# A change to a kernel

A Trainium2 kernel in raw Bass. Each change is traced through the code before it is run; then its result is given, and at the end why.

## The inputs

From the reference program:

~~~python
D_MODEL = 1024
BATCH = 1
SEQ = 256
DEPTH = 2
N_MIXERS = 4
N_META = 16
Q_BLOCK = 128
EPS = 1e-6
POOL_WINDOWS = (2, 4, 8, 16)
N_POOL_GROUPS = len(POOL_WINDOWS)
POOL_GROUP = D_MODEL // N_POOL_GROUPS
N_HEADS = 16
HEAD_DIM = D_MODEL // N_HEADS
MLA_HEADS = 16
MLA_Q_RANK = 384
MLA_KV_RANK = 256
MLA_NOPE = 64
MLA_ROPE = 32
MLA_V = 64
ROPE_THETA = 10000.0
D_FF = ((-(-8 * D_MODEL // 3) + 255) // 256) * 256
DEPTH_2 = 1
GRID_W = 64
CTX_LEN = 256
HEAD_DIM_2 = 64
NA_HEADS = 8
NA_WIDTH = NA_HEADS * HEAD_DIM_2
NA_WIN_H = 8
NA_WIN_W = 16
HY_WIDTH = D_MODEL // 2
HY_ORDER = 2
HY_SHORT = 3
HY_EMB = 33
HY_BANDS = (HY_EMB - 1) // 2
HY_FFN = 64
HY_FAST_DECAY = 0.3
HY_SLOW_DECAY = 1.5
HY_TARGET = 1e-2
HY_FILTER_SCALE = 0.008
HY_PROJ = (HY_ORDER + 1) * HY_WIDTH
FFN_HIDDEN = -(-(8 * D_MODEL) // (3 * 256)) * 256
N_MOD = 6
RMS_EPS = 1e-6
NEG_INF = -1e30
IN_WIDTH = 3 * NA_WIDTH + HY_PROJ + 2 * D_MODEL
_drawn_inputs = setup_inputs
def setup_inputs(seed=0):
    out = dict(first_inputs(seed))
    for name, value in second_inputs(seed + 1).items():
        if name != "x":
            out[name + "_2"] = value
    return out
def setup_inputs(seed=0):
    import zlib
    import numpy as np
    out = dict(_drawn_inputs(seed))
    spreads = {}
    factors = {'norm_mix': 2.685,
     'norm_ffn': 3.273,
     'pool_scale': 3.194,
     'final_norm': 2.719,
     'norm1_g_2': 8.0,
     'norm2_g_2': 31.6,
     'na_rpb_2': 64.0,
     'hy_conv_b_2': 8.0,
     'hy_sin_freq_2': 8.0,
     'final_g_2': 7.871}
    for name, (base, spread) in spreads.items():
        noise = np.random.default_rng([zlib.crc32(name.encode()), seed]).standard_normal(out[name].shape)
        drawn = base * np.exp(spread * noise) if base else spread * noise
        out[name] = __import__('jax').numpy.asarray(drawn.astype(out[name].dtype))
    for name, factor in factors.items():
        out[name] = (out[name] * factor).astype(out[name].dtype)
    return out
~~~

## The kernel

This version passes the check below. Parts that the changes do not touch are left out, as marked.

~~~python
from contextlib import ExitStack
import numpy as np
import concourse.bass as bass
from concourse import mybir
ACT = mybir.ActivationFunctionType
ALU = mybir.AluOpType
F32 = mybir.dt.float32
F32R = mybir.dt.float32r
BF16 = mybir.dt.bfloat16
LNEXP, SILU, EXPT = "natural_log_exp_and_others", "silu_and_others", "exp_and_others"
WARM = 20
LINES, STILL, MOVING, UNDER = 8, 2, 1, 0
# ... lines 13 to 15 left out
        self.sem, self.n, self.at = sem, 0, {}
# ... lines 17 to 19 left out
    def then_inc(self, signal, *moments, by=1):
        signal.n += by
        for m in moments:
            if self.inst is None:
                assert m not in signal.at, m
                signal.at[m] = signal.n
            assert signal.at[m] == signal.n, m
        if self.inst is not None:
            self.inst.then_inc(signal.sem, by)
class Engine:
    def __init__(self, e=None):
        self.e, self.seen, self.loaded = e, {}, None
        self.next_half, self.over, self.spent = 0, set(), 0
    def wait_ge(self, signal, moment):
        if self.e is None:
            return
        value = signal.at[moment]
        if self.seen.get(id(signal), 0) < value:
            self.e.wait_ge(signal.sem, value)
            self.seen[id(signal)] = value
# ... lines 40 to 44 left out
    def act(self, out, src, func, **kw):
        return Issued(self.e and self.e.activation(out, src, func, **kw))
    def tt(self, out, a, b, op):
        return Issued(self.e and self.e.tensor_tensor(out, a, b, op))
    def stt(self, out, in0, scalar, in1, op0, op1):
        return Issued(self.e and self.e.scalar_tensor_tensor(out=out, in0=in0, scalar=scalar, in1=in1, op0=op0, op1=op1))
    def ts(self, out, src, s1, s2, op0, op1=None):
        if op1 is None:
            return Issued(self.e and self.e.tensor_scalar(out, src, s1, s2, op0=op0))
        return Issued(self.e and self.e.tensor_scalar(out, src, s1, s2, op0=op0, op1=op1))
# ... lines 55 to 62 left out
    def mm(self, out, stat, mov, start, stop):
        return Issued(self.e and self.e.matmul(out, stat, mov, start=start, stop=stop))
    def tr(self, out, src, ident):
        return Issued(self.e and self.e.transpose(out, src, ident))
# ... lines 67 to 109 left out
class Stream:
# ... lines 111 to 154 left out
    def spent(self, name):
        return (self.base[name] + self.tiles[name]) // 8
    def slots(self):
        first, last = self.half_of(("gate", 0)), self.half_of(("out", 0))
        order = list(range(6))
        self.slot, self.before, holds = {}, {}, {}
# ... lines 161 to 190 left out
class Kernel:
# ... lines 192 to 194 left out
        self.S = {n: Signal(self.ctx.enter_context(nc.semaphore(n))) for n in SIGNALS}
        self.W = Stream()
# ... lines 197 to 199 left out
    def at(self, name, off, cols, dt=F32, parts=128):
        self.names += 1
        self.off[name] = off
        return self.nc.alloc_sbuf_tensor_at(f"{name}_{self.names}", [parts, cols], dt, offset=self.sb0 + off)
# ... lines 204 to 214 left out
    def line(self, off, r):
        a = (self.sb0 + off + 63) // 64
        return 64 * (a + (r - a) % LINES) - self.sb0
# ... lines 218 to 228 left out
        self.ident = self.cst[:, NCOLS:NCOLS + 128]
# ... lines 230 to 232 left out
        self.r0_off = o
# ... lines 234 to 237 left out
        self.small = put("small", 128)
# ... lines 239 to 251 left out
        self.ps = [self.ctx.enter_context(nc.psum_tensor(f"ps{i}", [128, 512], F32)) for i in range(8)]
# ... lines 253 to 308 left out
        before = self.W.raw_before[x]
# ... lines 310 to 344 left out
        src, load = self.source(use)
# ... lines 346 to 352 left out
    def casts(self, A, spent, most=None):
        W = self.W
# ... lines 355 to 361 left out
    def rest(self, E, use, signal):
        src, load = self.source(use)
        s = self.W.slot[use]
        E.wait_ge(self.S["w_hi"], use)
        E.tt(self.wl[s][:, :], src, self.wh[s][:, :].bitcast(F32), ALU.subtract).then_inc(signal, use)
    def rests(self, V, spent, late=False, most=None):
        W = self.W
        if late:
            V.spent, spent = spent, V.spent
        V.spent = max(V.spent, spent)
        end = W.halves if most is None else min(W.halves, V.next_half + most)
        while V.next_half < end:
            b = W.before[("half", V.next_half)]
            if b is not None and not (b[1] < spent if b[0] == "half" else b in V.over):
                break
            h = V.next_half
            if not self.on_pool(h):
                self.rest(V, ("half", h), self.S["w_lo"])
            V.next_half += 1
    def project(self, P, name, out, xh, xl, tile, lo=0, hi=None, wide=False):
        W = self.W
# ... lines 383 to 404 left out
    def memory_sb(self):
# ... lines 406 to 413 left out
        self.sk_ = [[area(f"k{n}{i}", T1, F32R, line=MOVING) for n in "hl"] for i in range(2)]
# ... lines 415 to 421 left out
        at = self.area(self.w0 + 12 * T1, self.w1)
        self.as_ = [at(f"a{i}", T1) for i in range(4)]
    def memory_context(self):
        put = self.area(self.line(self.w1, MOVING), self.w_tail)
        self.ada.append(self.cb[:, 1024:2048])
        self.CH, self.CL = put("ch", 2048, F32R), put("cl", 2048, F32R)
        self.ada += [self.at(f"ada{2 + i}", self.line(self.w1, MOVING) + 4096 * i, 1024)[:, :] for i in range(3)]
# ... lines 429 to 437 left out
    def memory_second(self):
# ... lines 439 to 443 left out
        w = self.area(self.w0 + 12 * T1, self.w1)
        self.rope, self.tmp = w("rope", 640), [w(f"tmp{i}", 256) for i in range(4)]
        w = self.area(self.w1, self.sb_end)
        nat = lambda i: (w(f"nath{i}", 512, F32R, line=UNDER), w(f"natl{i}", 512, F32R))
        self.nat = [nat(0), nat(1)]
        self.QQ = [tuple(w(f"nq{n}{i}", 256, F32R, line=STILL) for n in ("h", "l", "rh", "rl")) for i in range(2)]
        self.BB = [w(f"bias{i}", 512) for i in range(3)]
# ... lines 451 to 456 stand in the diff
        self.dftf = self.at("dftf", self.off["tmp4"], 512)
        self.khv = self.KH[:, :].rearrange("p (k c) -> p k c", k=4)
        self.klv = self.KL[:, :].rearrange("p (k c) -> p k c", k=4)
        self.vhv = self.VH[:, :].rearrange("p (k c) -> p k c", k=4)
        self.vlv = self.VL[:, :].rearrange("p (k c) -> p k c", k=4)
    def memory_tail(self):
        hb = self.area(self.h0, self.w0)
# ... lines 464 to 469 left out
        o = self.line(self.r0_off, STILL)
        self.FH, self.FL = self.at("fh", o, 512, F32R), self.at("fl", o + 2048, 512, F32R)
        self.GH, self.GL = self.at("gh", self.off["bias0"], 512, F32R), self.at("gl", self.off["s2"], 512, F32R)
        self.ksh = self.at("ksh", self.off["bias1"], 1024)
        z = self.line(self.off["nqh0"] - 64, MOVING)
# ... lines 475 to 481 left out
        put = self.area(self.line(self.w1, MOVING), self.sb_end)
# ... lines 483 to 493 left out
    def norm_square(self, A, N, d, t0, n, prev, table=None):
        S, x = self.S, self.x_tile(d, t0, n)
# ... lines 496 to 507 left out
        S = self.S
# ... lines 509 to 513 left out
        S = self.S
        ps = self.claim(P, 7, (S["norm_v"], ("u", N)))[:, :n]
# ... lines 516 to 520 left out
    def rsqrt_act(self, A, N, ps, n, prev):
        S, (a, b, c) = self.S, self.rt
# ... lines 523 to 526 left out
        A.act(a[:, :n], ps, ACT.Ln, bias=self.small[:, 96:97]).then_inc(S["norm_a"], ("ln", N))
        A.wait_ge(S["norm_a"], ("ln", N))
        A.act(b[:, :n], a[:, :n], ACT.Exp, scale=-0.5).then_inc(S["norm_a"], ("exp", N))
    def rsqrt_dve(self, V, N, R, ps, n):
        S, (a, b, c) = self.S, self.rt
# ... lines 532 to 536 left out
        V.ts(a[:, :n], c[:, :n], -0.5, 1.5, ALU.mult, ALU.add).then_inc(S["norm_v"], ("w", N))
# ... lines 538 to 540 left out
        A.act(self.xh(d, stride), self.x_tile(d, t0, n), ACT.Copy, scale=scale).then_inc(
            self.S["norm_a"], ("xh", N, d))
    def norm_lo(self, V, N, d, t0, n, scale, stride):
        V.wait_ge(self.S["norm_a"], ("xh", N, d))
        V.stt(self.xl(d, stride), self.x_tile(d, t0, n), scale, self.xh(d, stride).bitcast(F32), ALU.mult,
              ALU.subtract).then_inc(self.S["norm_v"], ("xl", N, d))
    def xl_ready(self, N):
        return lambda t: (self.S["norm_v"], ("xl", N, t))
    def add_x(self, V, N, d, t0, n, src, name, scale=None):
        S, x = self.S, self.x_tile(d, t0, n)
# ... lines 551 to 556 left out
        S = self.S
# ... lines 558 to 565 left out
        S = self.S
# ... lines 567 to 582 left out
    def start_dve(self, V):
        S, sm, X = self.S, self.small, self.X
# ... lines 585 to 600 left out
        V.ts(t, ss, 1.0 / 1024, 1e-6, ALU.mult, ALU.add).then_inc(S["st_v"], ("n0",))
# ... lines 602 to 607 left out
        V.ts(u, t, -0.5, 1.5, ALU.mult, ALU.add).then_inc(S["st_v"], ("n3",))
        V.wait_ge(S["st_v"], ("n3",))
        V.tt(sm[0:96, 84:87], u, y, ALU.mult).then_inc(S["st_v"], ("r",))
        for k in (0, 1):
            for j in range(3):
# ... lines 613 to 616 left out
                V.stt(self.al[j][:, c], self.xtok[j][:, c], sm[0:ROWS[j], 84 + j:85 + j],
                      self.ah[j][:, c].bitcast(F32), ALU.mult, ALU.subtract).then_inc(S["st_v"], ("al", k, j))
# ... lines 619 to 627 left out
        def low(d):
            V.wait_ge(S["st_a"], ("xh", d))
            V.stt(self.xl(d, T1), self.ps[POOLED[d]][:, :T1], sm[:, 88 + d:89 + d], self.xh(d, T1).bitcast(F32),
                  ALU.mult, ALU.subtract).then_inc(S["st_v"], ("xl", d))
# ... lines 632 to 654 left out
        S = self.S
# ... lines 656 to 658 left out
        S, n = self.S, 2 * T1
# ... lines 660 to 665 left out
        S = self.S
        ps = self.claim(P, 7, (S["norm_v"], ("u", "f0")))[:, :T1]
# ... lines 668 to 680 left out
        S, sm = self.S, self.small
# ... lines 682 to 733 left out
        S = self.S
# ... lines 735 to 762 left out
    def up_group(self, P, L, N, n, f, i, lo=0, hi=None):
        S, name = self.S, ("up", L, f, i)
# ... lines 765 to 769 left out
    def up_act(self, A, L, n, f, between=None):
        S, (g, u, hf) = self.S, self.fr[f % 2]
# ... lines 772 to 783 left out
        S = self.S
# ... lines 785 to 790 left out
    def up_dve(self, V, L, N, R, n, f, between=None, out=False):
        S, (g, u, hf) = self.S, self.fr[f % 2]
# ... lines 793 to 808 left out
        V.tt(self.H[L][1][:, s], hf[:, :n], self.H[L][0][:, s].bitcast(F32), ALU.subtract).then_inc(
            S["ffn_v"], ("hl", L, f))
    def down_group(self, P, L, N, n, d):
        S, name = self.S, ("down", L, d)
# ... lines 813 to 815 left out
    def first_pe(self, P):
        self.ring, self.banks = 0, (6, 3, 4, 0)
        up = lambda f, i, lo=0, hi=None: self.up_group(P, 0, "f0", T1, f, i, lo, hi)
        first = [(0, 0), (0, 1), (1, 0), (1, 1)]
# ... lines 820 to 844 left out
    def first_act(self, A):
        S = self.S
# ... lines 847 to 856 left out
        for f in range(FT):
            if f in (1, 5):
                self.mlp_act(A, f // 5)
            if f == 2:
                A.wait_ge(S["ld_cst"], ("load",))
                A.act(self.identb[:, :], self.ident, ACT.Copy).then_inc(S["st_a"], ("identb",))
# ... lines 863 to 880 left out
    def first_dve(self, V):
# ... lines 882 to 895 left out
        first = [(0, 0), (0, 1), (1, 0), (1, 1)]
# ... lines 897 to 912 left out
        S = self.S
# ... lines 914 to 930 left out
        S = self.S
# ... lines 932 to 938 left out
    def mlp_dve(self, V, layer, k):
        S, arg, tt, kk = self.S, self.farg, self.ftt, self.fkk
# ... lines 941 to 960 left out
        S = self.S
# ... lines 962 to 969 left out
    def mlp_rest(self, V):
        S = self.S
        V.wait_ge(S["filt_a"], ("hst",))
        V.tt(self.hst[64:128, :], self.hid[:, :], self.hst[0:64, :].bitcast(F32), ALU.subtract).then_inc(
# ... lines 974 to 977 left out
        S, W = self.S, self.W
# ... lines 979 to 981 left out
        for tt in (0, 1):
# ... lines 983 to 990 left out
        S, dc, c = self.S, self.decay[:, 512 * tt:512 * (tt + 1)], COLS["hy_m"] + tt
        before = (n, 0) if tt else (n - 1, 1)
# ... lines 993 to 1007 left out
    def taps_parts(self, V, n, tt):
        S, ev = self.S, self.even(tt)
# ... lines 1010 to 1016 left out
        V.tt(self.tf[:, :], self.tf[:, :], self.tg[:, :], ALU.subtract).then_inc(S["filt_v"], ("od", n, tt))
    def taps_low(self, V, n, tt):
        S, (hs, hl, ds, dl) = self.S, self.hsd
        s = slice(512 * tt, 512 * (tt + 1))
        V.wait_ge(S["filt_a"], ("hs", n, tt))
        V.tt(hl[:, s], self.even(tt)[:, :], hs[:, s].bitcast(F32), ALU.subtract).then_inc(S["filt_v"], ("hl", n, tt))
        V.wait_ge(S["filt_v"], ("od", n, tt))
        V.wait_ge(S["filt_a"], ("ds", n, tt))
        V.tt(dl[:, s], self.tf[:, :], ds[:, s].bitcast(F32), ALU.subtract).then_inc(S["filt_v"], ("dl", n, tt))
    def taps_act(self, A, n, tt):
        S, (hs, hl, ds, dl) = self.S, self.hsd
# ... lines 1028 to 1035 left out
        S = self.S
# ... lines 1037 to 1046 left out
        S = self.S
# ... lines 1048 to 1052 left out
        S = self.S
# ... lines 1054 to 1061 left out
        S = self.S
# ... lines 1063 to 1067 left out
        S = self.S
# ... lines 1069 to 1072 left out
        S, b = self.S, ADA_BUF[m]
        before = [i for i in range(m) if ADA_BUF[i] == b]
# ... lines 1075 to 1087 left out
    def ada_dve(self, V, name, place=0):
        S = self.S
        for m, part in ADA.get(name + (place,), ()):
# ... lines 1091 to 1095 left out
            elif part == 0:
                V.wait_ge(S["ada_a"], ("silu",))
                V.wait_ge(S[f"ld_at{b}"], ("ada", m))
                V.ttr(self.junk[:, :], w, self.cb[:, 0:1024], 1.0, 0.0, ALU.mult, ALU.add,
                      self.mod[:, m:m + 1]).then_inc(S["ada_v"], ("first", m))
            else:
                V.wait_ge(S["ada_v"], ("first", m))
# ... lines 1103 to 1105 left out
        S = self.S
# ... lines 1107 to 1110 left out
    def q_pe(self, P, p, lo=0, hi=None):
# ... lines 1112 to 1115 left out
    def kv_pe(self, P, k, p, lo=0, hi=None):
# ... lines 1117 to 1121 left out
        S, f = self.S, self.vf[p % 2]
# ... lines 1123 to 1133 left out
        S = self.S
# ... lines 1135 to 1148 left out
        S, a = self.S, self.as_[2 * h + qt]
# ... lines 1150 to 1163 left out
        S, out = self.S, self.ps[7][:, 256:512]
# ... lines 1165 to 1181 left out
    def sbo_pe(self, P, d, lo=0, hi=None):
        S = self.S
# ... lines 1184 to 1244 left out
        S = self.S
# ... lines 1246 to 1258 left out
        S, W = self.S, self.W
# ... lines 1260 to 1376 left out
    def sb_dve(self, V):
        S, W, R = self.S, self.W, self.R[0]
# ... lines 1379 to 1385 left out
        def ql(p, k):
# ... lines 1387 to 1390 left out
            V.tt(l[s, c], self.qf[p % 2][s, :], h[s, c].bitcast(F32), ALU.subtract).then_inc(S["sb_v"], ("ql", p, k))
# ... lines 1392 to 1398 left out
        def kl(p):
# ... lines 1400 to 1402 left out
            V.tt(l[:, :], self.kf[p % 2][:, :], h[:, :].bitcast(F32), ALU.subtract).then_inc(S["sb_v"], ("kl", p))
        def vl(p):
# ... lines 1405 to 1407 left out
            V.tt(self.pad(l), b[0:120, 0:256].rearrange("p (t k c) -> p t k c", t=2, k=2), self.pad(h).bitcast(F32),
                 ALU.subtract).then_inc(S["sb_v"], ("vl", p))
            for k in (0, 1):
                s, c = slice(32 * k, 32 * k + 32), slice(64 * k, 64 * k + 64)
                V.tt(tl[s, c], b[s, 256 + 64 * k:320 + 64 * k], th[s, c].bitcast(F32), ALU.subtract).then_inc(
# ... lines 1413 to 1427 left out
        def kept(p, h, qt):
            z, c, _ = part(p, h, qt)
            V.wait_ge(S["sb_v"], ("d2", p, h, qt))
            V.tt(c, z, c, ALU.subtract).then_inc(S["sb_v"], ("d3", p, h, qt))
        def atl(p, h):
            ah, al = self.sat[(2 * p + h) % 3]
            V.wait_ge(S["sb_a"], ("ath", p, h))
            V.tt(al[:, 128:512], self.ps[5 + h][0:120, 128:512], ah[:, 128:512].bitcast(F32), ALU.subtract).then_inc(
                S["sb_v"], ("atl", p, h))
        def ttl(p):
            th, tl = self.stail[p % 2]
            V.wait_ge(S["sb_a"], ("tth", p))
            V.tt(tl[:, :], self.ps[7][0:64, 0:TR], th[:, :].bitcast(F32), ALU.subtract).then_inc(
                S["sb_v"], ("ttl", p))
        def ol(p):
            c = slice(TR * p, TR * (p + 1))
            V.wait_ge(S["sb_a"], ("oh", p))
            V.tt(self.OL[:, c], self.ps[7][:, 256:512], self.OH[:, c].bitcast(F32), ALU.subtract).then_inc(
# ... lines 1446 to 1490 left out
    def layer1_pe(self, P):
        S = self.S
        up = lambda f, i, lo=0, hi=None: self.up_group(P, 1, "f1", TR, f, i, lo, hi)
        self.ring, self.banks = 0, (1, 2, 4, 3, 0)
        first = [(0, 0), (0, 1), (1, 0), (1, 1)]
# ... lines 1496 to 1512 left out
        S = self.S
        self.norm_sum(P, "x", TR)
        ps = self.claim(P, 5, (S["norm_v"], ("m",)))[:, :TR]
# ... lines 1516 to 1520 left out
        S, W = self.S, self.W
# ... lines 1522 to 1539 left out
        S, x = self.S, self.x_tile(d, M0, TR)
# ... lines 1541 to 1545 left out
        S = self.S
# ... lines 1547 to 1553 left out
        S = self.S
# ... lines 1555 to 1558 left out
    def ctx_dve(self, V, d):
        S = self.S
# ... lines 1561 to 1565 left out
        V.stt(t[:, :], self.ctxf[:, s], self.small[:, 8 + d:9 + d], self.crc[:, :], ALU.mult, ALU.mult).then_inc(
            S["ctx_v"], ("t", d))
    def ctx_lo(self, V, d):
        S, s = self.S, slice(TR * d, TR * (d + 1))
        V.wait_ge(S["ctx_a"], ("hi", d))
        V.stt(self.CL[:, s], self.ctmp[d % 2][:, :], self.mod[:, 48 + d:49 + d], self.CH[:, s].bitcast(F32), ALU.add,
              ALU.subtract).then_inc(S["ctx_v"], ("lo", d))
    def layer1_dve(self, V):
        S, W = self.S, self.W
# ... lines 1575 to 1580 left out
        for d in range(DT):
# ... lines 1582 to 1586 left out
            if d == 6:
                self.ada_bias(V, 47, (16, 32))
                self.gains(V, 16, (32, "g2_2", 16))
                V.ts(self.small[:, 24:32], self.mod[:, 16:24], 0.5, None, ALU.mult).then_inc(S["mod_v"], ("gains",))
# ... lines 1591 to 1600 left out
        S, m, s = self.S, self.mod, self.small
# ... lines 1602 to 1606 left out
        S = self.S
# ... lines 1608 to 1620 left out
    def key_ctx_pe(self, P, k):
        S, W = self.S, self.W
# ... lines 1623 to 1632 left out
        o.then_inc(S["na_p"], ("kc", k))
# ... lines 1634 to 1637 left out
    def perm_pe(self, P, kind, k):
        S = self.S
# ... lines 1640 to 1643 left out
        P.mm(b[:, :TR], self.rope[:, 512:640], f[:, :], True, True).then_inc(S["na_p"], ("perm", kind, k))
    def rot_f(self, kind, k):
        return self.tmp[3 * (k % 2) if kind == "k" else 0]
    def value_pe(self, P, c, side):
        S, W = self.S, self.W
# ... lines 1649 to 1652 left out
        for tt in (0, 1):
            i = 2 * side + tt
            bank = self.claim(P, 3 + i, (S["na_v"], ("vl", i))) if c == 0 else self.ps[3 + i]
            for j in (0, 1):
                k = 2 * c + j
                ts, ws = slice(128 * tt, 128 * (tt + 1)), slice(512 * j, 512 * (j + 1))
                P.wait_ge(*((S["ctx_v"], ("lo", k)) if side else (S["norm_v"], ("xl", "h", k))))
                P.mm(bank[:, :], ah[k][:, ts], self.wh[s][:, ws], k == 0, False)
                P.mm(bank[:, :], al[k][:, ts], self.wh[s][:, ws], False, False)
                o = P.mm(bank[:, :], ah[k][:, ts], self.wl[s][:, ws], False, k == 7)
            if c == 3 and not (side == 0 and tt == 1):
                o.then_inc(S["na_p"], ("v", i))
        if side == 0:
            o.then_inc(S["proj"], ("half", h))
    def query_pe(self, P, p):
        b = self.next_bank(P, ("nq", p), (self.S["na_a"], ("qf", p)))
        xh, xl = self.xs(TR)
        self.project(P, ("nq", p), b[:, :TR], xh, xl, self.xl_ready("h"))
    def hy_pe(self, P, c):
        b = self.next_bank(P, ("hy", c), (self.S["hy_v"], ("u2", c)))
        xh, xl = self.xs(TR)
        self.project(P, ("hy", c), b[:, :TR], xh, xl, self.xl_ready("h"))
    def hy_turn(self, P, c):
        S, t = self.S, self.tmp[3 + c % 2]
        b = self.next_bank(P, ("hyt", c), (S["hy_a"], ("z", c)))
        P.wait_ge(S["hy_v"], ("u2", c))
        P.tr(b[:, 0:128], t[:, 0:256:2], self.ident)
        P.tr(b[:, 128:256], t[:, 1:256:2], self.ident).then_inc(S["hy_p"], ("tr", c))
    def na_scores(self, P, p, h, qt):
        S, kk = self.S, 4 * p + 2 * h + qt
        uh, ul, rh, rl = self.QQ[h]
        bank, qc = self.claim(P, 3 + qt, (S["na_v"], ("min", kk))), slice(128 * qt, 128 * (qt + 1))
# ... lines 1685 to 1687 left out
        P.wait_ge(S["na_v"], ("qrl", p, h))
# ... lines 1689 to 1691 left out
            P.mm(bank[:, c], a[:, qc], self.klv[:, p, c], False, False)
            o = P.mm(bank[:, c], b[:, qc], self.khv[:, p, c], False, True)
        o.then_inc(S["na_p"], ("s", kk))
    def na_turn(self, P, p, h, qt):
        S, kk, hd = self.S, 4 * p + 2 * h + qt, 2 * p + h
        if qt == 0:
            self.claim(P, 5, (S["na_v"], ("atl", hd, 0)))
            self.claim(P, 6, (S["na_v"], ("atl", hd, 1)))
# ... lines 1700 to 1706 stand in the diff
        out = self.claim(P, 7, (S["na_v"], ("ol", hd)))[0:64, 0:256]
        vc = slice(64 * hd, 64 * (hd + 1))
        P.wait_ge(S["na_v"], ("vl", 3))
        for i in (0, 1):
            ah, al = self.nat[(2 * hd + i) % 3]
            P.wait_ge(S["na_v"], ("atl", hd, i))
            for j in (0, 1):
                kt, c = 2 * i + j, slice(256 * j, 256 * (j + 1))
                P.mm(out, self.vhv[:, kt, vc], ah[:, c], kt == 0, False)
                P.mm(out, self.vhv[:, kt, vc], al[:, c], False, False)
                o = P.mm(out, self.vlv[:, kt, vc], ah[:, c], False, kt == 3)
        o.then_inc(S["na_p"], ("av", hd))
# ... lines 1719 to 1765 left out
    def second_act(self, A):
        S, W = self.S, self.W
        first = W.half_of(("nk", 0))
        def kch(k):
            A.wait_ge(S["na_p"], ("kc", k))
# ... lines 1771 to 1787 left out
        def vh(i):
            A.wait_ge(*((S["proj"], ("half", first + 7)) if i == 1 else (S["na_p"], ("v", i))))
            A.act(self.vhv[:, i, :], self.ps[3 + i][:, :], ACT.Copy).then_inc(S["na_a"], ("vh", i))
        def qf(p):
# ... lines 1792 to 1795 left out
            A.wait_ge(S["proj"], ("nq", p))
            A.act(self.tmp[0][:, :], self.ps[self.bank[("nq", p)]][:, :TR], ACT.Copy, scale=ISQ).then_inc(
                S["na_a"], ("qf", p))
        def quh(p, h):
            s = slice(64 * h, 64 * h + 64)
            if p:
                A.wait_ge(S["na_p"], ("s", 4 * p - 3 + 2 * h))
# ... lines 1803 to 1809 left out
        def conv(c):
            t = self.G2[:, 256 * (c - 8):256 * (c - 7)] if c >= 8 else self.tmp[3 + c % 2][:, :]
            if 1 < c < 8:
                A.wait_ge(S["hy_p"], ("tr", c - 2))
            A.wait_ge(S["proj"], ("hy", c))
            A.act(t, self.ps[self.bank[("hy", c)]][:, :TR], ACT.Identity, bias=self.col("conv_b", c),
                  scale=self.col("conv_w", 12 + c)).then_inc(S["hy_a"], ("u", c))
        def turned(c):
            dst = (self.Z if c < 4 else self.G1)[:, :].rearrange("p (t c) -> p t c", t=2)
            A.wait_ge(S["hy_p"], ("tr", c))
            A.act(dst[:, :, 128 * (c % 4):128 * (c % 4 + 1)],
                  self.ps[self.bank[("hyt", c)]][:, 0:256].rearrange("p (t c) -> p t c", t=2), ACT.Copy).then_inc(
                S["hy_a"], ("z", c))
        def soft(kk):
            k, s = 32 + 4 * (kk % 8), self.SS[kk % 3]
            A.table(EXPT)
            A.wait_ge(S["na_v"], ("min", kk))
            A.act(s[:, :], s[:, :], ACT.Exp, bias=self.small[:, k:k + 1], scale=-1.0,
                  accum_out=self.small[:, k + 1:k + 2]).then_inc(S["na_a"], ("exp", kk))
        def ath(hd, i):
            if 2 * hd + i > 2:
                A.wait_ge(S["na_p"], ("av", (2 * hd + i - 3) // 2))
            else:
                A.wait_ge(S["na_p"], ("v", 3))
            A.wait_ge(S["na_p"], ("t", 2 * hd + 1))
            A.act(self.nat[(2 * hd + i) % 3][0][:, :], self.ps[5 + i][:, :], ACT.Copy).then_inc(
                S["na_a"], ("ath", hd, i))
        def oh(hd):
            p, h = hd // 2, hd % 2
            A.wait_ge(S["na_p"], ("av", hd))
# ... lines 1840 to 1844 left out
        self.casts(A, first)
        for k in range(1, 4):
            kch(k)
        for d in range(DT):
            xh(d)
        for k in range(4):
            kf(k)
            if k:
                krh(k - 1)
            self.casts(A, first + k + 1)
# ... lines 1855 to 1862 stand in the diff
            if p:
                oh(2 * p - 2)
                if 3 * p - 1 < 8:
                    turned(3 * p - 1)
                ath(2 * p - 1, 0), ath(2 * p - 1, 1)
            conv(3 * p)
            self.casts(A, W.spent(("hy", 3 * p)))
            qrh(p, 0), qrh(p, 1)
            if p:
                oh(2 * p - 1)
            conv(3 * p + 1)
            self.casts(A, W.spent(("hy", 3 * p + 1)))
            if 3 * p < 8:
                turned(3 * p)
            soft(4 * p), soft(4 * p + 1)
            conv(3 * p + 2)
            self.casts(A, W.spent(("hy", 3 * p + 2)))
            if 3 * p + 1 < 8:
                turned(3 * p + 1)
            soft(4 * p + 2)
# ... lines 1883 to 1888 stand in the diff
        oh(6)
        self.fwd_act(A, 0, 0)
        A.wait_ge(S["ld_dftg"], ("load",))
        A.wait_ge(S["na_v"], ("min", 15))
        A.act(self.GH[:, :], self.dftg[:, :], ACT.Copy).then_inc(S["hy_a"], ("tab", 1))
        ath(7, 0), ath(7, 1)
        self.gate_act(A, 1)
        self.fwd_act(A, 0, 1)
        oh(7)
    def second_dve(self, V):
        S, W, X = self.S, self.W, self.X
        first = W.half_of(("nk", 0))
        def kcl(k):
            V.wait_ge(S["na_a"], ("kch", k))
            V.tt(self.klv[:, k, 256:], self.ps[self.bank[("kc", k)]][:, :TR], self.khv[:, k, 256:].bitcast(F32),
                 ALU.subtract).then_inc(S["na_v"], ("kcl", k))
# ... lines 1905 to 1909 left out
        def mod(d):
# ... lines 1911 to 1914 left out
            V.stt(self.tmp[d % 5][:, :], self.x_tile(d, M0, TR), self.small[:, d:d + 1], self.R[1][:, :TR], ALU.mult,
                  ALU.mult).then_inc(S["na_v"], ("mod", d))
        def xl(d):
            V.wait_ge(S["norm_a"], ("xh", "h", d))
            V.stt(self.xl(d, TR), self.tmp[d % 5][:, :], self.mod[:, d:d + 1], self.xh(d, TR).bitcast(F32), ALU.add,
                  ALU.subtract).then_inc(S["norm_v"], ("xl", "h", d))
        def turn1(kind, k):
            V.wait_ge(S["ld_rope"], ("load",))
            V.wait_ge(S["na_a"], (kind + "f", k))
            if (kind, k) != ("k", 0):
                before = ("krl", k - 1) if kind == "k" else ("krl", 3) if k == 0 else ("qrl", k - 1, 1)
# ... lines 1926 to 1928 left out
        def turn2(kind, k):
            b = self.ps[self.bank[("perm", kind, k)]][:, :TR]
            V.wait_ge(S["na_p"], ("perm", kind, k))
            V.wait_ge(S["na_v"], ("r1", kind, k))
            V.tt(self.tmp[2][:, :], b, self.rope[:, 256:512], ALU.mult).then_inc(S["na_v"], ("rs", kind, k))
            V.wait_ge(S["na_v"], ("rs", kind, k))
            V.tt(self.tmp[1][:, :], self.tmp[1][:, :], self.tmp[2][:, :], ALU.add).then_inc(
                S["na_v"], ("rt", kind, k))
        def krl(k):
            V.wait_ge(S["na_a"], ("krh", k))
            V.tt(self.klv[:, k, 0:256], self.tmp[1][:, :], self.khv[:, k, 0:256].bitcast(F32), ALU.subtract).then_inc(
                S["na_v"], ("krl", k))
        def vl(i):
            V.wait_ge(S["na_a"], ("vh", i))
            V.tt(self.vlv[:, i, :], self.ps[3 + i][:, :], self.vhv[:, i, :].bitcast(F32), ALU.subtract).then_inc(
                S["na_v"], ("vl", i))
        def qul(p, h):
            s = slice(64 * h, 64 * h + 64)
            V.wait_ge(S["na_a"], ("quh", p, h))
            V.tt(self.QQ[h][1][s, :], self.tmp[0][s, :], self.QQ[h][0][s, :].bitcast(F32), ALU.subtract).then_inc(
                S["na_v"], ("qul", p, h))
        def qrl(p, h):
            s = slice(64 * h, 64 * h + 64)
            V.wait_ge(S["na_a"], ("qrh", p, h))
            V.tt(self.QQ[h][3][s, :], self.tmp[1][s, :], self.QQ[h][2][s, :].bitcast(F32), ALU.subtract).then_inc(
                S["na_v"], ("qrl", p, h))
        def conv(c):
            t = self.G2[:, 256 * (c - 8):256 * (c - 7)] if c >= 8 else self.tmp[3 + c % 2]
            b = self.ps[self.bank[("hy", c)]]
            V.wait_ge(S["hy_a"], ("u", c))
# ... lines 1959 to 1963 left out
        def least(kk):
            k = 32 + 4 * (kk % 8)
            if kk > 2:
                V.wait_ge(S["na_p"], ("t", kk - 3))
            V.wait_ge(S["na_v"], ("zero",))
            V.wait_ge(S["na_g"], ("b", kk))
            V.wait_ge(S["na_p"], ("s", kk))
# ... lines 1971 to 1981 stand in the diff
            V.tt(al[:, :], self.ps[5 + i][:, :], ah[:, :].bitcast(F32), ALU.subtract).then_inc(
                S["na_v"], ("atl", hd, i))
        def ol(hd):
            s, c = slice(64 * (hd % 2), 64 * (hd % 2) + 64), slice(256 * (hd // 2), 256 * (hd // 2 + 1))
            V.wait_ge(S["na_a"], ("oh", hd))
            V.tt(self.NL[s, c], self.ps[7][0:64, 0:256], self.NH[s, c].bitcast(F32), ALU.subtract).then_inc(
                S["na_v"], ("ol", hd))
# ... lines 1989 to 1991 left out
        self.rests(V, first)
# ... lines 1993 to 1998 left out
        for k in range(4):
            turn1("k", k)
            self.rests(V, first + k + 1)
            turn2("k", k), krl(k)
        V.wait_ge(S["na_p"], ("v", 3))
        for i, s in enumerate(self.QQ):
            for t in s:
                r0 = 64 * (1 - i)
# ... lines 2007 to 2028 stand in the diff
            self.rests(V, W.spent(("hy", 3 * p + 1)))
            least(4 * p), least(4 * p + 1), shares(4 * p), shares(4 * p + 1)
# ... lines 2031 to 2037 stand in the diff
        ol(6)
        self.fwd_split(V, 0, 0)
        self.rests(V, W.spent(("gate", 0)))
        V.wait_ge(S["hy_a"], ("tab", 1))
        V.wait_ge(S["na_p"], ("t", 14))
        V.tt(self.GL[:, :], self.dftg[:, :], self.GH[:, :].bitcast(F32), ALU.subtract).then_inc(S["hy_v"], ("tab", 1))
        atl(7, 0), atl(7, 1)
        self.fwd_products(V, 0, 0)
        self.fwd_sums(V, 0, 0)
        self.rests(V, W.spent(("gate", 1)))
        self.fwd_low(V, 0, 0)
        ol(7)
    def second_pool(self, G):
        S = self.S
# ... lines 2052 to 2060 left out
        G.dma(self.dftf[:, :], self.ins["dft1"][:, 0:512]).then_inc(S["ld_dftf"], ("load",), by=16)
# ... lines 2062 to 2065 left out
        for kk in range(16):
            hd, go = kk // 2, 128 if kk % 2 == 0 else 0
            G.wait_ge(S[f"ld_skew{hd % 2}"], ("head", hd))
            if kk > 2:
                G.wait_ge(S["na_v"], ("min", kk - 3))
            G.tt(self.BB[kk % 3][:, 0:256], self.skew[hd % 2][:, go:go + 256], self.cmask[:, :], ALU.add).then_inc(
                S["na_g"], ("b", kk))
            if kk % 2 and hd < 6:
                G.wait_ge(S["na_g"], ("b", kk))
# ... lines 2075 to 2085 left out
    def gate_pe(self, P, i):
        b = self.next_bank(P, ("gate", i), (self.S["hy_a"], ("gate", i)))
        xh, xl = self.xs(TR)
        self.project(P, ("gate", i), b[:, :TR], xh, xl, None)
    def gate_act(self, A, i):
# ... lines 2091 to 2093 left out
        A.act(dst, self.ps[self.bank[("gate", i)]][:, :TR], ACT.Tanh, scale=0.5).then_inc(self.S["hy_a"], ("gate", i))
# ... lines 2095 to 2099 left out
    def z_hi(self, A, n, half):
        S = self.S
        if n:
            A.wait_ge(S["hy_v"], ("z1", half))
        else:
            A.wait_ge(S["hy_a"], ("z", 3))
            A.wait_ge(S["na_p"], ("s", 15))
        A.act(self.zv(self.ZS[half][0]), self.z_part(half), ACT.Copy).then_inc(S["hy_a"], ("zh", n, half))
    def z_lo(self, V, n, half):
        S = self.S
        if n:
            V.wait_ge(S["hy_v"], ("z1", half))
        V.wait_ge(S["hy_a"], ("zh", n, half))
        zh, zl = self.ZS[half]
        V.tt(self.zv(zl), self.z_part(half), self.zv(zh).bitcast(F32), ALU.subtract).then_inc(
            S["hy_v"], ("zl", n, half))
    def z_next(self, V, half):
        S = self.S
        V.wait_ge(S["hy_a"], ("z", 7))
# ... lines 2119 to 2125 left out
    def fwd_before(self, n, half):
        if n:
            return self.S["hy_v"], ("yl", 0, half, 1)
        return (self.S["hy_v"], ("tab", 1)) if half else (self.S["na_v"], ("min", 15))
    def fwd_pe(self, P, n, half):
        S = self.S
        zh, zl = self.ZS[half]
        P.wait_ge(S["hy_v"], ("tab", 0))
# ... lines 2134 to 2146 left out
        S = self.S
# ... lines 2148 to 2157 left out
    def fwd_split(self, V, n, half):
        S = self.S
        be, a = self.ps[self.fwd_bank(0)], self.fwd_bufs(n, half)[0]
        V.wait_ge(*self.fwd_before(n, half))
        V.wait_ge(S["hy_a"], ("co", n, half))
        V.tt(a[:, :512], be[:, :], a[:, 512:], ALU.add).then_inc(S["hy_v"], ("u0", n, half))
        V.wait_ge(S["hy_v"], ("u0", n, half))
        V.tt(a[:, 512:], be[:, :], a[:, 512:], ALU.subtract).then_inc(S["hy_v"], ("u1", n, half))
    def fwd_products(self, V, n, half):
        S = self.S
# ... lines 2168 to 2174 left out
    def fwd_sums(self, V, n, half):
        S = self.S
        at, bt = self.fwd_bufs(n, half)
        a, b = self.pair(at), self.pair(bt)
        V.wait_ge(S["hy_v"], ("v1", n, half))
        V.tt(b[:, :, 0, :], b[:, :, 0, :], b[:, :, 1, :], ALU.subtract).then_inc(S["hy_v"], ("y1", n, half))
# ... lines 2181 to 2185 left out
        V.tt(at[:, 512:], bt[:, :512], bt[:, 512:], ALU.subtract).then_inc(S["hy_v"], ("w", n, half, 1))
    def fwd_low(self, V, n, half):
        S, a = self.S, self.fwd_bufs(n, half)[0]
        yh, yl = self.YS[half]
        for par in (0, 1):
            s = slice(512 * par, 512 * (par + 1))
            V.wait_ge(S["hy_v"], ("w", n, half, par))
            V.wait_ge(S["hy_a"], ("yh", n, half, par))
            V.tt(yl[:, s], a[:, s], yh[:, s].bitcast(F32), ALU.subtract).then_inc(S["hy_v"], ("yl", n, half, par))
    def fwd_high(self, A, n, half):
        S, a = self.S, self.fwd_bufs(n, half)[0]
        A.wait_ge(*((S["hy_p"], ("inv", 0, half)) if n else (S["na_p"], ("av", 7))))
        for par in (0, 1):
            s = slice(512 * par, 512 * (par + 1))
            A.wait_ge(S["hy_v"], ("w", n, half, par))
            A.act(self.YS[half][0][:, s], a[:, s], ACT.Copy).then_inc(S["hy_a"], ("yh", n, half, par))
    def inv_bank(self, n, half):
        return 5 + half
    def inv_pe(self, P, n, half):
        S = self.S
        yh, yl = self.YS[half]
        bank = self.claim(P, self.inv_bank(n, half), (S["hy_a"], ("inv", half)) if n else (S["hy_v"], ("z1", half)))
        P.wait_ge(S["hy_v"], ("tab", 1))
# ... lines 2209 to 2219 left out
        S = self.S
# ... lines 2221 to 2224 left out
    def hy_back(self, P, half):
        S, t = self.S, self.ab[4 * half]
        b = self.claim(P, 7, (S["hy_v"], ("gated", half)))
        P.wait_ge(S["hy_a"], ("inv", half))
# ... lines 2229 to 2234 left out
        S, t, c = self.S, self.ab[4 * half + 1], slice(512 * half, 512 * (half + 1))
# ... lines 2236 to 2239 left out
    def hy_hi(self, A, half):
        S, c = self.S, slice(512 * half, 512 * (half + 1))
        A.wait_ge(S["hy_v"], ("gated", half))
        A.act(self.YH[:, c], self.ab[4 * half + 1][:, :], ACT.Copy).then_inc(S["hy_a"], ("out", half))
    def hy_lo(self, V, half):
        S, c = self.S, slice(512 * half, 512 * (half + 1))
        V.wait_ge(S["hy_v"], ("gated", half))
        V.wait_ge(S["hy_a"], ("out", half))
        V.tt(self.YL[:, c], self.ab[4 * half + 1][:, :], self.YH[:, c].bitcast(F32), ALU.subtract).then_inc(
# ... lines 2249 to 2259 left out
    def out_proj_pe(self, P, d, lo=0, hi=None):
# ... lines 2261 to 2292 left out
    def tail_act(self, A):
        S, W = self.S, self.W
# ... lines 2295 to 2322 left out
        for d in range(DT):
# ... lines 2324 to 2328 left out
            A.act(self.MH[:, s], self.ab[(4 + d) % 8][:, :256], ACT.Copy).then_inc(S["hy_a"], ("mh", d))
# ... lines 2330 to 2337 left out
    def tail_dve(self, V):
        S, W = self.S, self.W
        rests = lambda n: self.rests(V, W.spent(("gate", n)))
# ... lines 2341 to 2370 left out
        for d in range(DT):
# ... lines 2372 to 2375 left out
            V.wait_ge(S["hy_a"], ("gate", d))
# ... lines 2377 to 2382 left out
        V.tt(self.pads()[:, :, 1:2], self.mod[:, 24:32].rearrange("p (d c) -> p d c", d=8),
             self.pads()[:, :, 0:1].bitcast(F32), ALU.subtract).then_inc(S["out_v"], ("shift",))
        def lower(d):
            s = slice(256 * d, 256 * (d + 1))
            V.wait_ge(S["hy_a"], ("mh", d))
            V.tt(self.ML[:, s], self.ab[(4 + d) % 8][:, :256], self.MH[:, s].bitcast(F32), ALU.subtract).then_inc(
                S["hy_v"], ("ml", d))
        for d in range(DT):
            s = slice(256 * d, 256 * (d + 1))
            V.wait_ge(S["hy_a"], ("gate", 8 + d))
# ... lines 2393 to 2410 left out
    def tail_pool(self, G):
        S = self.S
        G.wait_ge(S["na_p"], ("av", 7))
# ... lines 2414 to 2425 left out
    def last_group(self, P, f, i, lo=0, hi=None):
# ... lines 2427 to 2433 left out
    def last_pe(self, P):
        up = lambda f, i, lo=0, hi=None: self.last_group(P, f, i, lo, hi)
        self.ring, self.banks = 0, (3, 4, 6, 0, 1, 2, 5)
        first = [(0, 0), (0, 1), (1, 0), (1, 1)]
# ... lines 2438 to 2453 left out
        S, W = self.S, self.W
# ... lines 2455 to 2478 left out
    def last_dve(self, V):
        S, W, R, n = self.S, self.W, self.R[1], TR
        for f in range(FT):
# ... lines 2482 to 2498 left out
            V.tt(self.H[2][1][:, s], hf[:, :n], self.H[2][0][:, s].bitcast(F32), ALU.subtract).then_inc(
# ... lines 2500 to 2509 left out
        S, x = self.S, self.x_tile(d, M0, TR)
# ... lines 2511 to 2519 left out
        S = self.S
# ... lines 2521 to 2528 left out
        S = self.S
# ... lines 2530 to 2696 left out
~~~

## The check

Each version is built for the chip and then run in the instruction-level simulator with its race detector on. The run must end, and the outputs must be finite and agree with the reference within bounds. A version can fail by a data race, a semaphore race, a deadlock, NaN or inf, wrong values, a read of memory that it has not written, or a refusal by the build. The simulator fills memory that was never written with NaN and refuses most reads of bytes that still belong to an earlier tile. The race detector takes semaphore waits and drains, with what follows from them, as order. Queue order serves between TensorE's matmuls and transposes, except in the row-tile case below; on another engine it does not order a compute instruction's write after an earlier compute instruction's read, whatever the distance. It also counts as data races, when nothing orders them, two engines on one PSUM bank and 32-partition quadrant, reads included; two matmuls from different row tiles of one tiling mode into one bank and quadrant; and two Pool instructions in which different Q7 cores both read or both write the same 16 partitions, the cores being counted from each operand's start partition. A wait on an engine's compute instruction covers its earlier compute instructions. Most reads of SBUF or PSUM bytes last written under another tensor's name are refused, padding included.

## Change 1, to the kernel above

~~~diff
--- before.py
+++ after.py
@@ -451,6 +451,7 @@
         self.nat.append(nat(2))
         self.SS = [w(f"s{i}", 512) for i in range(3)]
         self.NH, self.NL = w("onh", 1024, F32R, line=MOVING), w("onl", 1024, F32R)
+        self.diag = [self.at("diag0", self.line(self.r0_off, STILL) + 4096, 128), w("diag1", 128)]
         w = self.area(self.x_end, self.x0 + 4 * DT * PAIR)
         self.skew.append(w("skew1", 384))
         self.tmp.append(w("tmp4", 256))
@@ -1700,7 +1701,8 @@
         P.wait_ge(S["na_v"], ("p", kk))
         for kt in range(4):
             c = 256 * (kt % 2) + 128 * qt
-            o = P.tr(self.ps[5 + kt // 2][:, c:c + 128], self.SS[kk % 3][:, 128 * kt:128 * (kt + 1)], self.ident)
+            o = P.mm(self.ps[5 + kt // 2][:, c:c + 128], self.SS[kk % 3][:, 128 * kt:128 * (kt + 1)],
+                     self.diag[kk % 2][:, :], True, True)
         o.then_inc(S["na_p"], ("t", kk))
     def na_av(self, P, hd):
         S = self.S
@@ -1855,8 +1857,6 @@
         krh(3)
         vh(2), vh(3), vh(0), vh(1)
         self.casts(A, first + 8)
-        A.wait_ge(S["ld_dftf"], ("load",))
-        A.act(self.FH[:, :], self.dftf[:, :], ACT.Copy).then_inc(S["hy_a"], ("tab", 0))
         for p in range(4):
             qf(p), quh(p, 0), quh(p, 1)
             self.casts(A, W.spent(("nq", p)))
@@ -1883,6 +1883,9 @@
             ath(2 * p, 0), ath(2 * p, 1)
             if p < 3:
                 soft(4 * p + 3)
+            if p == 0:
+                A.wait_ge(S["ld_dftf"], ("load",))
+                A.act(self.FH[:, :], self.dftf[:, :], ACT.Copy).then_inc(S["hy_a"], ("tab", 0))
         self.z_hi(A, 0, 0), self.z_hi(A, 0, 1)
         soft(15)
         self.gate_act(A, 0)
@@ -1971,11 +1974,14 @@
             V.ttr(self.SS[kk % 3][:, :], self.ps[3 + kk % 2][:, :], self.BB[kk % 3][:, :], -1.0, 3.0e38, ALU.add,
                   ALU.min, self.small[:, k:k + 1]).then_inc(S["na_v"], ("min", kk))
         def shares(kk):
-            k, s = 32 + 4 * (kk % 8), self.SS[kk % 3]
+            k = 32 + 4 * (kk % 8)
             V.wait_ge(S["na_a"], ("exp", kk))
             V.recip(self.small[:, k + 2:k + 3], self.small[:, k + 1:k + 2]).then_inc(S["na_v"], ("rec", kk))
             V.wait_ge(S["na_v"], ("rec", kk))
-            V.ts(s[:, :], s[:, :], self.small[:, k + 2:k + 3], None, ALU.mult).then_inc(S["na_v"], ("p", kk))
+            if kk > 1:
+                V.wait_ge(S["na_p"], ("t", kk - 2))
+            V.ts(self.diag[kk % 2][:, :], self.ident, self.small[:, k + 2:k + 3], None, ALU.mult).then_inc(
+                S["na_v"], ("p", kk))
         def atl(hd, i):
             ah, al = self.nat[(2 * hd + i) % 3]
             V.wait_ge(S["na_a"], ("ath", hd, i))
@@ -2007,22 +2013,21 @@
                 o = V.memset(t[r0:r0 + 64, :].bitcast(F32), 0.0)
         o.then_inc(S["na_v"], ("zero",))
         vl(2), vl(3), vl(0), vl(1)
-        self.rests(V, first + 8)
-        V.wait_ge(S["hy_a"], ("tab", 0))
-        V.tt(self.FL[:, :], self.dftf[:, :], self.FH[:, :].bitcast(F32), ALU.subtract).then_inc(S["hy_v"], ("tab", 0))
+        self.rests(V, first + 8, most=3)
         for p in range(4):
-            if p:
-                least(4 * p - 1), shares(4 * p - 1)
             qul(p, 0), qul(p, 1)
             turn1("q", p)
             if p:
                 ol(2 * p - 2)
-            self.rests(V, W.spent(("nq", p)))
             if p:
+                self.rests(V, W.spent(("nq", p)))
                 atl(2 * p - 1, 0), atl(2 * p - 1, 1)
             conv(3 * p)
-            turn2("q", p), qrl(p, 0), qrl(p, 1)
-            self.rests(V, W.spent(("hy", 3 * p)))
+            turn2("q", p)
+            self.rests(V, W.spent(("nq" if p == 0 else "hy", 3 * p)))
+            qrl(p, 0), qrl(p, 1)
+            if p == 0:
+                self.rests(V, W.spent(("hy", 0)))
             if p:
                 ol(2 * p - 1)
             conv(3 * p + 1)
@@ -2031,7 +2036,15 @@
             conv(3 * p + 2)
             least(4 * p + 2)
             self.rests(V, W.spent(("hy", 3 * p + 2)))
+            if p < 3:
+                least(4 * p + 3)
             atl(2 * p, 0), atl(2 * p, 1), shares(4 * p + 2)
+            if p < 3:
+                shares(4 * p + 3)
+            if p == 0:
+                V.wait_ge(S["hy_a"], ("tab", 0))
+                V.tt(self.FL[:, :], self.dftf[:, :], self.FH[:, :].bitcast(F32), ALU.subtract).then_inc(
+                    S["hy_v"], ("tab", 0))
         least(15)
         self.z_lo(V, 0, 0), self.z_lo(V, 0, 1)
         shares(15)
~~~

### Trace

1. The hunks in order.
 - `memory_second`: adds `self.diag`, two fp32 [128, 128] tiles. `diag0` is at `line(r0_off, STILL) + 4096`, and `diag1` comes after `onl`.
 - `na_turn`: four `P.tr` of `SS[kk % 3]` into banks 5 and 6 become four `P.mm` with `diag[kk % 2]` as the moving operand.
 - `second_act`: the wait on `ld_dftf` and the copy `dftf` -> `FH` (`hy_a ("tab", 0)`) leave the place before the `p` loop. They go to the end of trip p = 0.
 - `shares`: scales `ident` into `diag[kk % 2]` and no longer scales `SS` in place. It adds a wait on `na_p ("t", kk - 2)`.
 - `second_dve`: the first `rests` gets `most=3`, the `FL` subtraction moves to the end of trip p = 0, and `least`/`shares(4p+3)` move from the start of trip p+1 to the end of trip p. Some `rests` calls are reordered.

2. Arithmetic of `na_turn`. The Trainium skill (TensorE: Matmul & The Clock Gate) gives `lhsT.T @ rhs`. With stationary `SS[:, 128kt:128kt+128]` and moving `diag`, out[m, n] = sum over q of SS[q, m] * diag[q, n] = SS[n, m] * share[n]. That is the transposed, normalised block. Both operands are fp32 in SBUF, as in `P.mm(b[:, :TR], self.rope[:, 512:640], f[:, :], True, True)`, and the output is 128 fp32 columns in one bank. Off-diagonal products are zero times an exponential. Exponentials are at most 1 because the bias is the row minimum at scale -1, so no NaN arises.

3. Do four `start=True` matmuls per score tile spoil each other in a bank? Each clears only bits and writes its own columns. kk even uses c = 0 and 256, and kk odd uses c = 128 and 384. No later matmul in banks 5 or 6 adds to them before `ath` and `atl` read. Closed.

4. Who orders `SS` and `diag`?
 - `shares(kk)` waits `("exp", kk)`, and P waits `("p", kk)`, so P's read of `SS` follows A's write.
 - `least(kk)` waits `("t", kk - 3)` before rewriting the `SS` slot.
 - For `diag`, kk = 0 and 1 write fresh tiles, kk = 2 waits t 0, and kk = 15 waits t 13. Each write follows the last read of its slot.
 - `ident` was loaded under `ld_cst`. A waits for that load in `first_act`, and V waits on many later A increments, so V's read is ordered.

5. Places of the tiles. `FH` and `FL` take `o` to `o + 4096` and `diag0` starts at `o + 4096`, so these do not overlap. The lines that lay out what else follows `r0_off`, the value of `sb_end`, and the limit check for `diag1` are left out. The total cannot be formed, and nothing printed shows a clash.

6. Does moving `least(3)` make a cycle?
 - V at p = 0 issues least 0, least 1, shares 0, shares 1, conv 2, least 2, least 3, then `atl(0, 0)`.
 - `least(3)` needs t 0, b 3 and s 3. b 3 needs min 0. s 3 claims bank 4 after min 1. t 0 needs p 0. All these come earlier on V.
 - A issues soft 2, `ath(0, ·)` (which needs t 1), then soft 3 (which needs min 3). `shares(3)` needs exp 3 and t 1.
 - No cycle shows. P's program order is left out.
 - At the last trip, `p < 3` skips both, and `least(15)` and `shares(15)` follow the loop. Every kk from 0 to 15 is covered once.

7. The moved `FH` copy. Where do the bytes of `dftf` lie? `self.dftf = self.at("dftf", self.off["tmp4"], 512)` spans 2048 bytes from the start of `tmp4`. `self.tmp` holds tmp0 to tmp3 and then `self.tmp.append(w("tmp4", 256))`, so `self.tmp[4]` is exactly the first 1024 bytes of `dftf`. Who writes `tmp[4]` during trip p = 0?

8. A's `conv(c)` uses `self.tmp[3 + c % 2][:, :]` for c < 8. At p = 0:
 - `conv(0)` writes tmp3.
 - `conv(1)` writes tmp4 with `A.act(t, ...)`.
 - `conv(2)` writes tmp3.
 - V's `conv(1)` then works on the same tile, and `hy_turn(1)` reads it on TensorE.

 Only after those does A reach `A.wait_ge(S["ld_dftf"], ("load",))` and read `self.dftf[:, :]`.

9. Before the change, the wait and the copy stood ahead of `qf(0)`, so the load had landed before `conv(1)` wrote. Is there still an order between the DMA and `conv(1)`?
 - `G.dma(self.dftf[:, :], ...).then_inc(S["ld_dftf"], ("load",), by=16)` is issued by `second_pool` before its kk loop.
 - Its completion is carried by `ld_dftf`, and the only printed waiter is A at the end of trip 0.
 - `A.conv(1)` waits on `("proj", ("hy", 1))`; the `("tr", c - 2)` wait applies only for 1 < c. The projection says nothing of the load.
 - Pool's first `("b", kk)` increments follow the DMA in issue order only. The Trainium skill (DMA: Bandwidth & Descriptors) says the ordering available is the completion semaphore, and that increment is no longer waited for before the write.

 So the DMA's write of `dftf[:, 0:256]` and ACT's write of `tmp4` are unordered.

10. Could the load instead be held until after `conv(1)` by a wait left out of `second_pool`? Lines 2052 to 2060 are left out. The passing version has A wait for the load before every `conv`, so any wait ahead of this unchanged DMA had to be satisfiable without `conv(1)`. Such waits cannot order the load after it. The race stands.

11. The same move has further consequences.
 - If the load lands early, the `FH` copy reads columns 0 to 255 last written under `tmp4`. That is a refused read, and as data it would be convolution values in place of the DFT table.
 - V's `FL` subtraction reads `dftf` under the same conditions.
 - At p = 1, A's `conv(3)` writes tmp4 again after waiting `("tr", 1)` and `("hy", 3)`. Neither names V's `("tab", 0)`.

12. Ranking. The overlap of `dftf` and `tmp4` is in printed lines, so failure is close to certain. The first meeting is ACT's `conv(1)` write against the DMA write, with the wait that ordered them gone. The detector should report it before A reaches the late copy. The foreign-name read at the end of trip p = 0 is the second candidate, if the read check reports before the race does. The forecast is a data race on the bytes shared by `tmp4` and `dftf`.

Verdict before the run: it fails with a data race (chance of passing: 4 in 100).

### Result

The version failed with a data race.

~~~text
RaceCondition: Single-core race (core 0)
WRITE(tmp4_188_236) without proper synchronization with prior op WRITE(dftf_189_237) that updates ld_dftf to 16, but this WRITE only waited on ld_dftf >= 0. The prior op is SDMA packets on SWDGE queue 0 (qPoolDynamic) engines 0,1,2,3,4,5,6,7,8,9,10,11,12,13,14,15 (#20 on engine 0).
Prior Instruction I-13958 :  PL DMACopy wait:S[norm_v]>=61 out=[dt.float32@dftf_189_237_set:[[512, 128], [1, 512]]] in=[dt.float32@dft1_set:[[1024, 128], [1, 512]]] queue=qPoolDynamic mode=Copy oob_is_err=True cce_op=AluOpType.bypass single_packet=False ant_dge_precooked=False  update:S[ld_dftf]+=16
Current Instruction I-10308 : ACT Activation wait:S[proj]>=195 out=[dt.float32@tmp4_188_236_set:[[256, 128], [1, 256]]] in=[dt.float32@ps0_set:[[512, 128], [1, 256]], dt.float32@cst_1_49_set+110:[[384, 128], [1, 1]], dt.float32@cst_1_49_set+86:[[384, 128], [1, 1]], 0] func=ActivationFunctionType.Identity  update:S[hy_a]++1
~~~

## Trying a fix

Step 9 found it: ACT's `conv(1)`, waiting `proj>=195`, writes `tmp4_188_236` over `dftf_189_237` with `ld_dftf >= 0`. The moved copy caused it. A repair needs both reads, for `FH` and `FL`, finished before that write; their former places also cover step 11's hazards.

~~~diff
--- before.py
+++ after.py
@@ -1858,4 +1858,6 @@
         vh(2), vh(3), vh(0), vh(1)
         self.casts(A, first + 8)
+        A.wait_ge(S["ld_dftf"], ("load",))
+        A.act(self.FH[:, :], self.dftf[:, :], ACT.Copy).then_inc(S["hy_a"], ("tab", 0))
         for p in range(4):
             qf(p), quh(p, 0), quh(p, 1)
@@ -1884,7 +1886,4 @@
             if p < 3:
                 soft(4 * p + 3)
-            if p == 0:
-                A.wait_ge(S["ld_dftf"], ("load",))
-                A.act(self.FH[:, :], self.dftf[:, :], ACT.Copy).then_inc(S["hy_a"], ("tab", 0))
         self.z_hi(A, 0, 0), self.z_hi(A, 0, 1)
         soft(15)
@@ -2015,4 +2014,6 @@
         vl(2), vl(3), vl(0), vl(1)
         self.rests(V, first + 8, most=3)
+        V.wait_ge(S["hy_a"], ("tab", 0))
+        V.tt(self.FL[:, :], self.dftf[:, :], self.FH[:, :].bitcast(F32), ALU.subtract).then_inc(S["hy_v"], ("tab", 0))
         for p in range(4):
             qul(p, 0), qul(p, 1)
@@ -2042,8 +2043,4 @@
             if p < 3:
                 shares(4 * p + 3)
-            if p == 0:
-                V.wait_ge(S["hy_a"], ("tab", 0))
-                V.tt(self.FL[:, :], self.dftf[:, :], self.FH[:, :].bitcast(F32), ALU.subtract).then_inc(
-                    S["hy_v"], ("tab", 0))
         least(15)
         self.z_lo(V, 0, 0), self.z_lo(V, 0, 1)
~~~

ACT again waits for the load before `conv(1)`, and V reads `dftf` before `turn2("q", 0)`, whose result ACT likely awaits in `qrh(0, 0)`. V's new wait adds no cycle, since `qul(0, 0)` already waits for a later ACT instruction. The diagonal matmuls and the moved `least` stay. A second fault may have been hidden: `diag0` beside left-out tiles after `r0_off`, or TensorE's left-out order against `least(4p+3)`. These weigh moderately. Chance of passing: 77 in 100.

The patched version passed the check.

The run confirms that both `dftf` reads in their former places remove the race, and that no second fault that the check can see was hidden; the patched version was not run on a chip. It cures the fault, but takes back the deferral of the `FH` copy and the `FL` subtraction. On ACT the gap between `conv(0)` and `conv(1)` may have been another place for the wait and the copy, if V's read were also ordered before `conv(1)`. The try says that a repair needs both reads finished before that write; that holds only while `dftf` and `tmp4` share bytes and the load comes ahead of that write. That V's read precedes the write rests on left-out `qrh` lines, as the forecast's "likely" says.

## Why change 1 failed

The Trainium skill (DMA: Bandwidth & Descriptors) decides the case: only the full completion count shows that a load's data has landed. Before the change, ACT's load wait ahead of the `p` loop supplied that order for all its later writes to the shared bytes.

On hardware the results could be wrong. A load that lands before `conv(1)` has half its table overwritten before `FH` and `FL` read it. A later one can overwrite convolution values.

The trace in hindsight. The trace's forecast was right, and steps 7 to 9 decided it.

Step 10 reasoned around left-out Pool lines. The message settles that doubt: the DMA is the prior op and the write of `conv(1)` the current one, so the DMA had not waited on anything from `conv(1)`. Steps 4, 5 and 6 rested partly on left-out lines. The patched version keeps `diag`, its placement and the moved `least`/`shares`, and passes, which settles those doubts for the simulator.

Step 11's further faults, the late reads of `dftf` and `conv(3)` against V's `FL` read, were not reached by the failing run. The patched version has both reads ahead of the `p` loop in each engine's program, V's being ordered before ACT's `conv(1)` likely through `qrh`.

To carry over. When a load's wait and the reads of its buffer are moved later, look up every tile that shares the buffer's bytes and check that no write to one falls between the old place and the new. Check the other engine's read of that buffer as well.
